# A change to a kernel

A Trainium2 kernel in raw Bass. Each change is traced through the code before it is run; then its result is given, and at the end why.

## The inputs

From the reference program:

~~~python
D_MODEL = 1024
BATCH = 1
SEQ = 256
DEPTH = 2
GRID_W = 64
CTX_LEN = 256
HEAD_DIM = 64
MIX_WIDTH = D_MODEL
RET_WIDTH = MIX_WIDTH // 4
SSD_WIDTH = MIX_WIDTH // 2
NA_WIDTH = MIX_WIDTH - RET_WIDTH - SSD_WIDTH
RET_HEADS = RET_WIDTH // HEAD_DIM
RET_DK = HEAD_DIM
SSD_HEADS = SSD_WIDTH // HEAD_DIM
SSD_HEADDIM = HEAD_DIM
SSD_GROUPS = 2
SSD_STATE = 64
SSD_CONV = 3
NA_HEADS = NA_WIDTH // HEAD_DIM
NA_WIN_ROWS = 8
NA_WIN_COLS = 16
NA_QBLOCK_COLS = 16
NA_KEY_COLS = NA_QBLOCK_COLS + NA_WIN_COLS
SCAN_CHUNK = 128
N_EXPERTS = 16
N_GROUPS = 4
EXPERTS_PER_GROUP = N_EXPERTS // N_GROUPS
TOP_K = 2
D_EXPERT = D_MODEL // 2
ROPE_BASE = 10000.0
EPS = 1e-6
IN_COLS = 4 * RET_WIDTH + 2 * SSD_WIDTH + 2 * SSD_GROUPS * SSD_STATE + 2 * SSD_HEADS + 3 * NA_WIDTH
SSD_XBC = SSD_WIDTH + 2 * SSD_GROUPS * SSD_STATE
SSD_XB = SSD_WIDTH + SSD_GROUPS * SSD_STATE
kernel_name = "hybrid_prefix_retention_ssd_natten_moe"
~~~

The reference program's inputs, by name, type and shape:

~~~text
x: float32 [1, 256, 1024]
c: float32 [1, 1024]
ctx: float32 [1, 256, 1024]
c_ctx: float32 [1024]
w_mod: float32 [2, 1024, 6144]
b_mod: float32 [2, 6144]
norm_mix: float32 [2, 1024]
norm_ffn: float32 [2, 1024]
w_in: float32 [2, 1024, 3088]
w_out: float32 [2, 1024, 1024]
ret_decay_f: float32 [2, 4]
ret_decay_b: float32 [2, 4]
ssd_conv_w: float32 [2, 3, 768]
ssd_conv_b: float32 [2, 768]
ssd_dt_bias_f: float32 [2, 8]
ssd_dt_bias_b: float32 [2, 8]
ssd_a_log_f: float32 [2, 8]
ssd_a_log_b: float32 [2, 8]
ssd_d: float32 [2, 8]
ssd_norm: float32 [2, 512]
na_q_norm: float32 [2, 64]
na_k_norm: float32 [2, 64]
na_rpb: float32 [2, 4, 15, 31]
router_w: float32 [1024, 16]
router_b: float32 [16]
w_gate: float32 [2, 16, 1024, 512]
w_up: float32 [2, 16, 1024, 512]
w_down: float32 [2, 16, 512, 1024]
~~~

## The kernel

This version passes the check below. Parts that the changes do not touch are left out, as marked.

~~~python
from contextlib import ExitStack
import math
import numpy as np
import concourse.bass as bass
from concourse import mybir
F32 = mybir.dt.float32
U32 = mybir.dt.uint32
I32 = mybir.dt.int32
ALU = mybir.AluOpType
ACT = mybir.ActivationFunctionType
AX = mybir.AxisListType
P = 128
D = 1024
KD = D // P
DEPTH = 2
GRID = 64
CTX = 256
SEQ = 256
TOK = CTX + SEQ
NT = TOK // P
HD = 64
# ... lines 22 to 24 left out
NE = 16
FE = 512
# ... lines 27 to 29 left out
IN_PIECES = (("bc_dt", 2048, 272), ("x", 1536, 512), ("ret_qk", 0, 512), ("na_qk", 2320, 512),
             ("ret_vg", 512, 512), ("z", 1024, 512), ("na_v", 2832, 256))
N_IN = len(IN_PIECES) - 1
# ... lines 33 to 40 left out
C_SIN = C_COS + 128
C_TRI = C_SIN + 128
# ... lines 43 to 49 stand in the diff
N_ROWP = 1072
def shape_constants():
    c = np.zeros((P, N_CONST), np.float32)
    u = np.arange(P)[:, None]
    v = np.arange(P)[None, :]
# ... lines 55 to 61 left out
    inv = (1.0 / (10000.0 ** (np.arange(16, dtype=np.float32) / 16))).astype(np.float32)
    for n in range(2):
        t = np.arange(P) + n * P
        for axis, pos in enumerate((t // GRID, t % GRID)):
            ang = pos[:, None].astype(np.float32) * inv
            for half in range(2):
                at = n * 64 + axis * 32 + half * 16
                c[:, C_COS + at:C_COS + at + 16] = np.cos(ang)
                c[:, C_SIN + at:C_SIN + at + 16] = np.sin(ang) * (1 if half else -1)
    i = np.arange(4)
# ... lines 72 to 78 stand in the diff
    es = ExitStack()
    with es:
        sems = {}
        def S(name):
            if name not in sems:
                sems[name] = es.enter_context(nc.semaphore(name))
            return sems[name]
        def per_layer(name, l):
            T = len(tiles(l))
            jobs = in_jobs(l)
            a, d = emptied(jobs, len(jobs))
            table = {
                "mod_pe": mod_units(l), "mod_row": mod_units(l), "in_pe": len(jobs), "in_act": a, "in_dve": d, "out_pe": N_OUT * T, "res_dve": N_OUT * T,
# ... lines 92 to 102 left out
            table.update(dict.fromkeys(("mf_dve", "mb_pool", "diag_pe"), 2 * T))
            table.update(dict.fromkeys(("s_pe", "mx_dve", "p_act", "pt_pe", "pt_dve", "pv_pe"), NA_H * T))
# ... lines 105 to 111 stand in the diff
        def sb(name, *shape):
            return es.enter_context(nc.sbuf_tensor(name, [P, *shape], F32))
        h = sb("h", NT, D)
        featT = sb("featT", KD, TOK)
        tokA = sb("tokA", NT, D)
        ring = sb("ring", 2, SLOT)
        const = sb("const", N_CONST)
        colp = sb("colp", DEPTH, N_COLP)
        condT = sb("condT", KD, 2)
# ... lines 121 to 127 stand in the diff
        pw = sb("pw", 64)
        zero8 = sb("zero8", KD)
# ... lines 130 to 133 left out
        arena = sb("arena", ARENA)
        cursor = [0]
        def carve(*shape):
            n = int(np.prod(shape))
# ... lines 138 to 171 left out
        Pm = carve(2, 512)
# ... lines 173 to 209 left out
        hs = carve(FE)
# ... lines 211 to 225 left out
        aff = carve(NT, NE)
# ... lines 227 to 238 left out
        row2 = carve(2, NT)
        row_i = carve(2, NT).bitcast(U32)
# ... lines 241 to 247 stand in the diff
        def flat(bank, n):
            return ps[:, bank:bank + (n + 511) // 512, :].rearrange("p a b -> p (a b)")[:, 0:n]
        def scan_out(k, g, place, n=1):
            half = NH * HD // 2
            bank, c = divmod((half * g if k == 0 else 2 * half * (1 + g) + half * (k - 1)) + HD * place, 512)
            assert c + HD * n <= 512
            return ps[:, bank, c:c + HD * n]
# ... lines 255 to 259 left out
        def heads(ap, n):
            return ap.rearrange("p (a b) -> p a b", a=n)
# ... lines 262 to 274 left out
        def repeat(ap, n):
            return ap.unsqueeze(1).to_broadcast([P, n, ap.shape[1]])
# ... lines 277 to 284 stand in the diff
            jobs += [("z", "t", t, "A") for t in tiles(l)]
            return jobs
        def emptied(jobs, upto):
            a = sum(j[3] == "A" for j in jobs[:upto])
            return a, upto - a
        def cols_needed(l, piece, t):
            full = l < DEPTH - 1 or t >= 2
            return {"ret_qk": (0 if full else 256, 512), "ret_vg": (0, 512 if full else 256),
                    "z": (0, 512), "na_qk": (0 if full else 256, 512)}[piece]
# ... lines 294 to 301 left out
        def dve_jobs_done(l, name, i):
            jobs = in_jobs(l)
# ... lines 304 to 355 left out
        def use_of(piece):
            kind, l, n = piece
# ... lines 358 to 367 left out
        def sum_order(l):
            T = len(tiles(l))
            return [(n, t) for n in (1, 0) for t in range(T)]
        def backs(l, q, first, n_round):
            T = len(tiles(l))
# ... lines 373 to 396 left out
        rows_in = [nc.dram_tensor(f"ffn_rows{l}", (P * len(tiles(l)), D), F32, kind="Internal").ap() for l in range(DEPTH)]
        rows_out = [nc.dram_tensor(f"expert_rows{l}", (NO_ROW + 1, D), F32, kind="Internal").ap() for l in range(DEPTH)]
        block = es.enter_context(nc.Block())
        @block.sync
        def _(sp):
            sp.dma_start(const[:, :], ins["consts"]).then_inc(S("ld_const"), 16)
            sp.dma_start(condT[:, :, :], ins["condT"]).then_inc(S("ld_cond"), 16)
            def load_tokens():
# ... lines 405 to 411 stand in the diff
                    sp.dma_start(colp[:, l, :], ins["colp"][l]).then_inc(S("ld_colp"), 16)
            def load_static(piece):
                kind, l, n = piece
                w = IN_PIECES[n][2] if kind == "in" else 512
                src = ins[f"w_in{n}"][l] if kind == "in" else ins["w_" + kind][l, n]
                k = slot_of(piece)
                sp.dma_start(slots[k][:, 0:KD * w], src).then_inc(S(f"piece{k}"), 16)
            def layer_rows(l):
                rp = ins["rowp"]
                sp.dma_start(rowp, bass.AP(rp.tensor, l * N_ROWP, [[0, P], [1, N_ROWP]])).then_inc(S("ld_rowp"), 16)
                sp.dma_start(bias.rearrange("p a b c -> p (a b c)"), ins["bias"][l]).then_inc(S("ld_bias"), 16)
            for l in range(DEPTH):
                nt = len(tiles(l))
                mine = [q for q in static_pieces() if l == (max(stream_of(q) - 1, 0) if q[0] == "mod" else q[1])]
                if l > 0:
                    sp.wait_ge(S("up_pe"), (first + R) * NE)
                for m, piece in enumerate(mine):
                    if l > 0 and m == 2:
                        for w in ("h_end0", "h_end1"):
                            sp.wait_ge(S(w), upto(w, l - 1, len(tiles(l - 1)) // 2))
                        layer_rows(l)
                    if before(piece) is not None and not (l > 0 and m < 2):
                        name, ll, value = use_of(before(piece))
                        sp.wait_ge(S(name), upto(name, ll, value))
                    load_static(piece)
                    if piece == ("mod", *STREAMS[l + 1][3]):
                        sp.wait_ge(S("st_pe"), upto("st_pe", l, 6))
                        sp.dma_start(nvw.rearrange("p k c -> p (k c)"), ins[f"w_in{N_IN}"][l]).then_inc(S("ld_nvw"), 16)
# ... lines 440 to 444 left out
                def load_expert(e, c, j):
# ... lines 446 to 448 left out
                    sp.dma_start(slots[slot], w).then_inc(S(f"slot{slot}"), 16)
                sp.wait_ge(S("na_out"), upto("na_out", l, nt))
# ... lines 451 to 453 left out
                for n in range(N_OUT):
                    name, ll, value = use_of(("out", l, n))
                    sp.wait_ge(S(name), upto(name, ll, value))
                load_expert(0, 0, 0)
                load_expert(0, 0, 1)
                sp.wait_ge(S("zero_pool"), 1)
# ... lines 460 to 462 left out
                sp.wait_ge(S("order_dve"), upto("order_dve", l, 1))
                with sp.Fori(1, R * (NE // 2)) as i:
                    for c in range(2):
                        e = sp.value_load(order_i[0:1, bass.ds((i % (NE // 2)) * 2 + c, 1)], min_val=0, max_val=NE - 1)
                        for j, name in enumerate(("gate_pe", "up_pe", "dn_pe")):
                            sp.wait_ge(S(name), first * NE + i * 2 + (c - 1))
                            load_expert(e, c, j)
            sp.wait_ge(S("no_row"), 16 * DEPTH)
            for t in range(2):
                w = ("h_end0", "h_end1")[t]
                sp.wait_ge(S(w), upto(w, DEPTH - 1, 1))
                sp.dma_start(out[P * t:P * t + P, :], h[:, 2 + t, :]).then_inc(S("stored"), 16)
            sp.wait_ge(S("stored"), 32)
        @block.tensor
        def _(pe):
            mm = nc.tensor.matmul
            tr = nc.tensor.transpose
            pe.wait_ge(S("ld_const"), 16)
            def piece(q, w=512):
                return slots[slot_of(q)][:, 0:KD * w].rearrange("p (k c) -> p k c", k=KD)
# ... lines 483 to 489 left out
            def mod_unit(l, u):
                n, c = divmod(u * mod_width(l), 512)
                q = ("mod", *STREAMS[l][n])
                if c == 0:
                    pe.wait_ge(S(f"piece{slot_of(q)}"), landed(q))
# ... lines 495 to 515 left out
            def norm_transpose(l, which, ts, blocks=range(KD)):
# ... lines 517 to 519 left out
                for k in blocks:
# ... lines 521 to 523 left out
                    for j, t in enumerate(ts):
                        i = tr(ps[:, 1 + k % 4, P * t:P * t + P], tokA[:, t, P * k:P * k + P], ident)
                    i.then_inc(S(which + "_tr"), 1)
            def project(l):
                jobs = in_jobs(l)
# ... lines 529 to 538 stand in the diff
                        pe.wait_ge(S("in_act"), upto("in_act", l, a))
                        if d:
                            pe.wait_ge(S("in_dve"), upto("in_dve", l, d))
                    bank = ps[:, n % 4, :]
                    if kind == "f":
                        c = P * (i % 4)
                        lo = 0 if (l < DEPTH - 1 or i != 5) else CTX
                        for k in range(KD):
# ... lines 547 to 556 stand in the diff
                            o = mm(bank[:, lo:hi], featT[:, k, P * i:P * i + P], W[:, k, lo:hi],
                                   start=k == 0, stop=k == KD - 1)
# ... lines 559 to 583 left out
            def turn_na_operands(l):
                jobs = in_jobs(l)
                pe.wait_ge(S("in_dve"), upto("in_dve", l, emptied(jobs, len(jobs))[1]))
                pe.wait_ge(S("ret_evac"), upto("ret_evac", l, NT))
                for t in range(NT):
# ... lines 589 to 592 left out
                    for b in range(0 if full else 2, 4):
                        i = tr(ps[:, 6 + t % 2, P * b:P * b + P], nqk[:, t, P * b:P * b + P], ident)
                    i.then_inc(S("naT_tr"), 1)
            def decay_sums(l):
# ... lines 597 to 599 left out
                for n, (tri, a) in enumerate(((LE, f), (GE, b), (GT, f), (LT, b))):
                    mm(ps[:, 4, 48 * n:48 * n + 48], tri, a, start=True, stop=True)
                mm(ps[:, 4, 192:288], ONE, Aall[:, :, :], start=True, stop=True).then_inc(S("cum_pe"), 1)
            def states(l):
                pe.wait_ge(S("x_evac"), upto("x_evac", l, 5))
                pe.wait_ge(S("ret_evac"), upto("ret_evac", l, NT))
                for n, (d, t) in enumerate(STATE_STEPS):
                    pe.wait_ge(S("vw_dve"), upto("vw_dve", l, n + 1))
                    if n >= 2:
                        pe.wait_ge(S("h_dve"), upto("h_dve", l, n - 1))
                    bank = ps[:, 3 + n % 2, :]
                    for g in range(2):
                        mm(bank[64 * g:64 * g + 64, 0:256], Bt[:, t, 64 * g:64 * g + 64],
                           VW[:, 6 * g:6 * g + 4, :], start=True, stop=True)
                    for r in range(RET_H):
                        i = mm(bank[64 * (r % 2):64 * (r % 2) + 64, 256 + 64 * (r // 2):320 + 64 * (r // 2)],
# ... lines 616 to 620 left out
            def scan_tile(l, n, t):
# ... lines 622 to 635 left out
                for g in range(2):
                    s = slice(64 * g, 64 * g + 64)
                    mm(ps[:, 6 + g, 0:P], BCT[s, 0, c], BCT[s, 1, c], start=True, stop=True)
                for r in range(RET_H):
                    s = slice(64 * (r % 2), 64 * (r % 2) + 64)
                    o = P * (1 + r // 2)
                    i = mm(ps[:, 6 + r % 2, o:o + P], retT[s, 2 + r // 2, c], retT[s, r // 2, c],
                           start=True, stop=True)
                i.then_inc(S("sc_pe"), 1)
                if n > 0:
                    pe.wait_ge(S("comb_dve"), upto("comb_dve", l, n))
                else:
                    pe.wait_ge(S("in_act"), upto("in_act", l, emptied(in_jobs(l), len(in_jobs(l)))[0]))
                for d in dirs_of(t):
                    pe.wait_ge(S("h_dve"), upto("h_dve", l, 6))
                    for g in range(2):
                        s = slice(64 * g, 64 * g + 64)
                        for place in (0, 2):
                            mm(scan_out(1 + d, g, place, 2), BCT[s, 1, c], Hs[s, d, t, HD * place:HD * (place + 2)],
                               start=True, stop=True)
                    for r in range(RET_H):
                        s = slice(64 * (r % 2), 64 * (r % 2) + 64)
                        mm(scan_out(1 + d, r % 2, 4 + r // 2), retT[s, r // 2, c],
# ... lines 659 to 672 left out
                for r in range(RET_H):
                    g, o = r // 2, 256 + 64 * (r % 2)
                    i = mm(scan_out(0, g, 4 + r % 2), Mret[:, r, :], XV[:, t, 384 * g + o:384 * g + o + 64],
# ... lines 676 to 679 left out
            def scan(l):
# ... lines 681 to 684 left out
                mm(ps[:, 6, :], GT, rf[:, 0:4, :], start=True, stop=False)
                mm(ps[:, 6, :], LT, rbk[:, 0:4, :], start=False, stop=True).then_inc(S("seg_pe"), 1)
                states(l)
                for n, t in enumerate(tiles(l)):
                    scan_tile(l, n, t)
            def na_values(l):
                pe.wait_ge(S("ld_nvw"), upto("ld_nvw", l, 16))
                for t in range(NT):
                    for k in range(KD):
                        i = mm(ps[:, 6 + t // 2, 256 * (t % 2):256 * (t % 2) + 256], featT[:, k, P * t:P * t + P], nvw[:, k, :],
                               start=k == 0, stop=k == KD - 1)
                    i.then_inc(S("nv_pe"), 1)
            def attention(l):
                un = att_units(l)
                pe.wait_ge(S("comb_dve"), upto("comb_dve", l, len(tiles(l))))
                def scores(n):
                    t, hd = un[n]
                    s = slice(64 * (hd % 2), 64 * (hd % 2) + 64)
                    keys = TOK if t >= 2 else CTX
                    if n >= 2:
                        pe.wait_ge(S("p_act"), upto("p_act", l, n - 1))
                    lat = t >= 2
                    i = mm(ps[:, n % 2, 0:keys], naT[s, hd // 2, P * t:P * t + P], naT[s, 2 + hd // 2, 0:keys],
                           start=True, stop=not lat)
                    if lat:
                        j = 2 - 2 * (t - 2)
                        pe.wait_ge(S("ld_bias"), upto("ld_bias", l, 16))
                        i = mm(ps[:, n % 2, CTX:TOK], ident, bias[:, hd, j:j + 4, :], start=False, stop=True)
                    i.then_inc(S("s_pe"), 1)
# ... lines 714 to 722 left out
                def values(n):
# ... lines 724 to 731 left out
                    for b in range(nk):
                        i = mm(ps[:, 4 + 2 * (tile % 2), 64 * hd:64 * hd + 64], PT[:, n % 2, b, :],
                               nav[:, b, 64 * hd:64 * hd + 64], start=b == 0, stop=b == nk - 1)
                    i.then_inc(S("pv_pe"), 1)
                N = len(un)
                scores(0)
                for n in range(N):
                    if n + 1 < N:
                        scores(n + 1)
                    if n >= 1:
                        values(n - 1)
                    for u in mod_at(l + 1, "unit", n):
                        mod_unit(l + 1, u)
                    turn(n)
                values(N - 1)
                mod_end(l + 1)
            def output(l):
                ts = tiles(l)
                pe.wait_ge(S("na_out"), upto("na_out", l, len(ts)))
                for k in range(KD):
                    if k >= 2:
                        pe.wait_ge(S("mixT"), upto("mixT", l, k - 1))
                    for t in ts:
                        i = tr(ps[:, 6 + k % 2, P * t:P * t + P], tokA[:, t, P * k:P * k + P], ident)
# ... lines 756 to 760 left out
                for half in range(N_OUT):
                    p = ("out", l, half)
                    pe.wait_ge(S(f"piece{slot_of(p)}"), landed(p))
# ... lines 764 to 773 left out
            def gate_rows(l, which):
# ... lines 775 to 777 left out
                for seg in segs(l):
                    for hf in range(2):
                        i = mm(ps[:, 2 * seg + hf, :], ONE, diag[:, seg, 512 * hf:512 * hf + 512],
                               start=True, stop=True)
                i.then_inc(S(f"row{which}_pe"), 1)
            def router(l):
                ts = tiles(l)
# ... lines 785 to 799 stand in the diff
                    if k == 4:
                        turn_affinities(l)
                    if k >= 4:
                        pe.wait_ge(S("turn_act"), upto("turn_act", l, k - 3))
                    for t in tiles(l):
                        i = tr(ps[:, 4 + k % 4, P * t:P * t + P], featT[:, k, P * t:P * t + P], ident)
                    i.then_inc(S("turn_pe"), 1)
            def places(l):
                pe.wait_ge(S("chosen_dve"), upto("chosen_dve", l, 1))
                n = NE * len(tiles(l))
                mm(ps[:, 3, 0:n], LT, chosen[:, 0:4 * len(tiles(l)), :], start=True, stop=True)
                mm(ps[:, 2, 0:n], ONE, chosen[:, 0:4 * len(tiles(l)), :], start=True, stop=True).then_inc(S("pos_pe"), 1)
            def experts(l):
                ts = tiles(l)
                T = len(ts)
# ... lines 815 to 831 left out
                def wide(r, q, m):
# ... lines 833 to 836 left out
                    W = weights(r, q, m, KD)
# ... lines 838 to 854 left out
                def down(r, q):
# ... lines 856 to 858 left out
                    W = weights(r, q, 2, 4)
# ... lines 860 to 893 left out
            modulation(0)
            for l in range(DEPTH):
                norm_transpose(l, "a", range(NT), range(4 if l == 0 else 0, KD))
                project(l)
                scan(l)
                na_values(l)
                attention(l)
                output(l)
                gate_rows(l, 1)
                norm_transpose(l, "f", tiles(l))
                router(l)
# ... lines 905 to 908 left out
        def _(act):
            A = nc.scalar.activation
            chain = [0]
            def link(ins):
                chain[0] += 1
                ins.then_inc(S("act_chain"), 1)
                act.wait_ge(S("act_chain"), chain[0])
            act.wait_ge(S("ld_cond"), 16)
            act.wait_ge(S("sil_zero"), 1)
            A(silT[:, :, 0:2], condT[:, :, :], ACT.Silu).then_inc(S("sil"), 1)
            def mod_rows(l, units):
                for u in units:
                    act.wait_ge(S("mod_pe"), upto("mod_pe", l, u + 1))
                    A(mod_copy(l, u), mod_row(l, u), ACT.Identity).then_inc(S("mod_row"), 1)
            def square_rows(l, which, ts):
                for t in ts:
# ... lines 925 to 929 left out
                    A(tokA[:, t, :], h[:, t, :], ACT.Square, accum_out=stat[:, t:t + 1]).then_inc(S(which + "_sq"), 1)
# ... lines 931 to 940 left out
            def project(l):
                jobs = in_jobs(l)
                act.wait_ge(S("pad_zero"), upto("pad_zero", l, 1))
                for n, (name, kind, i, eng) in enumerate(jobs):
# ... lines 945 to 951 left out
                    if (name, i) == ("z", tiles(l)[0]):
                        act.wait_ge(S("cum_pe"), upto("cum_pe", l, 1))
                        A(EX, ps[:, 4, 0:288], ACT.Exp).then_inc(S("ex_act"), 1)
                    act.wait_ge(S("in_pe"), upto("in_pe", l, n + 1))
                    bank = ps[:, n % 4, :]
                    if kind == "f":
                        if l < DEPTH - 1 or i != 5:
# ... lines 959 to 964 stand in the diff
                        if i in tiles(l):
                            o = A(tokA[:, i, 0:256], bank[:, 256:512], ACT.Silu)
                        o.then_inc(S("in_act"), 1)
                    else:
                        A(tokA[:, i, 256:768], bank, ACT.Silu).then_inc(S("in_act"), 1)
                    if (name, i) == ("z", tiles(l)[len(tiles(l)) // 2 - 1]):
                        turn_na_operands(l)
            def convolved(l):
                for n, f in enumerate((4, 5, 0, 1, 2, 3)):
                    act.wait_ge(S("conv_dve"), upto("conv_dve", l, n + 1))
                    dst = xT[:, f, :] if f < 4 else BCT[:, f - 4, :]
                    if f == 5 and l == DEPTH - 1:
                        dst = dst[:, CTX:TOK]
                    A(dst, dst, ACT.Silu).then_inc(S("conv_act"), 1)
            def na_norm(l):
                for t in range(NT):
# ... lines 981 to 984 left out
                    A(sq[:, lo:512], nqk[:, t, lo:512], ACT.Square).then_inc(S("na_sq"), 1)
            def turn_scan_operands(l):
                for n, f in enumerate((4, 0, 1, 2, 3)):
# ... lines 988 to 991 left out
                    A(dst, src, ACT.Identity).then_inc(S("x_evac"), 1)
                for t in range(NT):
                    lo = 0 if t in tiles(l) else 2
                    act.wait_ge(S("ret_tr"), upto("ret_tr", l, t + 1))
                    A(retT[:, lo:4, P * t:P * t + P], heads(ps[:, 6 + t % 2, :], 4)[:, lo:4, :],
                      ACT.Identity).then_inc(S("ret_evac"), 1)
            def turn_na_operands(l):
                for t in range(NT):
                    lo = 0 if t in tiles(l) else 2
                    act.wait_ge(S("naT_tr"), upto("naT_tr", l, t + 1))
                    A(naT[:, lo:4, P * t:P * t + P], heads(ps[:, 6 + t % 2, :], 4)[:, lo:4, :],
                      ACT.Identity).then_inc(S("naT_evac"), 1)
            def softplus(l):
                act.wait_ge(S("ld_rowp"), upto("ld_rowp", l, 16))
                A(nA[:, :, :], heads(rowp[:, R_DEC:R_DEC + 24], 2), ACT.Exp).then_inc(S("nA_act"), 1)
                act.wait_ge(S("dt_abs"), upto("dt_abs", l, 1))
                link(A(dta[:, :, :], dta[:, :, :], ACT.Exp, scale=-1.0))
                A(dta[:, :, :], dta[:, :, :], ACT.Ln, bias=1.0).then_inc(S("dt_ln"), 1)
            def scan(l):
                act.wait_ge(S("seg_pe"), upto("seg_pe", l, 1))
                A(Eret[:, :, :], heads(ps[:, 6, :], 4), ACT.Exp).then_inc(S("e_act"), 1)
                for n in range(len(STATE_STEPS)):
                    mod_rows(l + 1, mod_at(l + 1, "state", n))
                def decays(n):
# ... lines 1016 to 1019 left out
                    A(E[:, :, :], heads(flat(6, 1024), SSD_H), ACT.Exp).then_inc(S("e_act"), 1)
# ... lines 1021 to 1034 left out
            def na_values(l):
                for b in range(NT // 2):
                    act.wait_ge(S("nv_pe"), upto("nv_pe", l, 2 * b + 2))
                    A(nav[:, 2 * b:2 * b + 2, :], heads(ps[:, 6 + b, :], 2), ACT.Identity).then_inc(S("nv_act"), 1)
            def attention(l):
                for n, (t, hd) in enumerate(att_units(l)):
# ... lines 1041 to 1044 left out
                    A(Pm[:, n % 2, 0:keys], ps[:, n % 2, 0:keys], ACT.Exp, bias=nmx[:, n:n + 1],
                      accum_out=nsum[:, n:n + 1]).then_inc(S("p_act"), 1)
                    mod_rows(l + 1, mod_at(l + 1, "unit", n))
            def mixT(l):
                ts = tiles(l)
                lo, hi = P * ts[0], P * ts[-1] + P
                for k in range(KD):
                    act.wait_ge(S("mix_tr"), upto("mix_tr", l, k + 1))
                    A(featT[:, k, lo:hi], ps[:, 6 + k % 2, lo:hi], ACT.Identity).then_inc(S("mixT"), 1)
            def gate_rows(l, which):
                act.wait_ge(S(f"row{which}_pe"), upto(f"row{which}_pe", l, 1))
                for seg in segs(l):
                    A(grow[:, seg, :], flat(2 * seg, 1024), ACT.Identity).then_inc(S(f"row{which}"), 1)
# ... lines 1058 to 1068 stand in the diff
                act.wait_ge(S("turn_act"), upto("turn_act", l, KD))
                act.dma_start(rows_in[l].rearrange("(t p) d -> p t d", p=P), tokA[:, ts[0]:NT, :]
                              ).then_inc(S("f_stored"), 16)
            def experts(l):
                T, t0 = len(tiles(l)), tiles(l)[0]
                act.wait_ge(S("f_stored"), upto("f_stored", l, 16))
                A(tokA[:, t0:NT, :].rearrange("p t (k c) -> p (t k) c", c=P), repeat(ONE, T * KD), ACT.Identity, scale=0.0
                  ).then_inc(S("acc_zero"), 1)
                first, R = load_rounds(act, l)
                def turned_x(r, u):
# ... lines 1079 to 1081 left out
                    A(XT[:, u % 2, :, :], heads(flat(5, 1024), KD), ACT.Identity).then_inc(S("xT_act"), 1)
                def silu(r, q):
# ... lines 1084 to 1087 left out
                    A(hs[:, 0:n], ps[:, 0, 0:n], ACT.Silu).then_inc(S("hs_act"), 1)
                def turned_h(r, q):
# ... lines 1090 to 1093 left out
                    A(hT[:, 0:n, :], heads(ps[:, 2, 0:P * n], n), ACT.Identity).then_inc(S("hT_act"), 1)
# ... lines 1095 to 1139 left out
        def _(dve):
            V = nc.vector
            chain = [0]
            def link(ins):
                chain[0] += 1
                ins.then_inc(S("dve_chain"), 1)
                dve.wait_ge(S("dve_chain"), chain[0])
            def after(ins, name, l, n):
                ins.then_inc(S(name), 1)
# ... lines 1149 to 1179 left out
            def norm_evac(l, which):
                m = 0 if which == "a" else 1
                dve.wait_ge(S("modA"), upto("modA", l + m, 1))
                for k in range(1, KD, 2):
                    dve.wait_ge(S(which + "_tr"), upto(which + "_tr", l, k + 1))
                    for seg in (segs(l) if which == "f" else [0, 1]):
                        c = slice(CTX * seg, CTX * seg + CTX)
                        i = V.tensor_scalar(featT[:, k, c], ps[:, 1 + k % 4, c], modA[:, l, m, k, seg:seg + 1],
                                            mod[:, l, 24 * m + k, seg:seg + 1], ALU.mult, ALU.add)
                    i.then_inc(S(which + "_evac_dve"), 1)
            def project(l):
                jobs = in_jobs(l)
                for n, (name, kind, i, eng) in enumerate(jobs):
                    if eng != "D":
# ... lines 1194 to 1200 stand in the diff
                        dve.wait_ge(S("in_dve"), upto("in_dve", l, 1))
                        V.scalar_tensor_tensor(dta[:, :, :], dtr[:, :, :], -1.0, dtr[:, :, :], ALU.mult, ALU.max
# ... lines 1203 to 1207 left out
                    V.tensor_copy(dst[:, i, lo:hi], bank[:, lo:hi]).then_inc(S("in_dve"), 1)
                    if (name, i) == ("na_qk", NT - 1):
                        log_decays(l)
                        ret_triangle(l)
                        na_squares(l)
# ... lines 1213 to 1219 stand in the diff
                    w = [colp[:, l, L_CW + 3 * f + j:L_CW + 3 * f + j + 1] for j in range(3)]
                    src = [xpad[:, f, sg, j:j + CTX] for j in range(3)]
# ... lines 1222 to 1226 left out
            def na_squares(l):
                ts = tiles(l)
                for t in range(NT):
                    lo = 0 if t in ts else 4
                    dve.wait_ge(S("na_sq"), upto("na_sq", l, t + 1))
                    V.tensor_reduce(rs[:, t, lo:8], heads(sq, 8)[:, lo:8, :], AX.X, ALU.add
# ... lines 1233 to 1268 left out
            def chunk_weights(l):
# ... lines 1270 to 1273 left out
                T = heads(EX[:, 192:288], 2 * NT)
# ... lines 1275 to 1279 left out
            def states(l):
# ... lines 1281 to 1287 left out
                for n, (d, t) in enumerate(STATE_STEPS):
# ... lines 1289 to 1292 left out
                    bank = ps[:, 3 + n % 2, 0:384]
                    new = Hs[:, d, STATE_NEXT[d, t], :]
                    if n < 2:
                        V.tensor_copy(new, bank).then_inc(S("h_dve"), 1)
                    else:
# ... lines 1298 to 1303 left out
                        V.tensor_tensor(new, new, bank, ALU.add).then_inc(S("h_dve"), 1)
# ... lines 1305 to 1337 left out
            def scan_tail(l, n):
# ... lines 1339 to 1342 left out
                V.tensor_tensor(y2s, ys, heads(tokA[:, t, 256:768], 2), ALU.mult).then_inc(S("yz_dve"), 1)
# ... lines 1344 to 1371 left out
            def attention(l):
# ... lines 1373 to 1393 left out
                N = len(un)
# ... lines 1395 to 1407 left out
            def residual(l):
# ... lines 1409 to 1412 left out
                for t in ts:
                    for half in range(N_OUT):
                        c = slice(512 * half, 512 * half + 512)
                        dve.wait_ge(S("out_pe"), upto("out_pe", l, n + 1))
                        link(V.tensor_tensor(Pm[:, n % 2, :], grow[:, t // 2, c], ps[:, 4 + n % 2, :], ALU.mult))
                        V.tensor_tensor(h[:, t, c], h[:, t, c], Pm[:, n % 2, :], ALU.add).then_inc(S("res_dve"), 1)
                        n += 1
            def route(l):
                ts = tiles(l)
                T = len(ts)
                t0 = ts[0]
# ... lines 1424 to 1433 stand in the diff
                a, b, c, d = fl(g1), fl(g2), fl(g3), fl(g4)
                e = [s4[:, :, j] for j in range(4)]
# ... lines 1436 to 1464 left out
            def assign(l):
                ts = tiles(l)
                T, t0 = len(ts), ts[0]
# ... lines 1468 to 1501 left out
            def experts(l):
                ts = tiles(l)
                T, t0 = len(ts), ts[0]
# ... lines 1505 to 1530 left out
                def product(r, q):
# ... lines 1532 to 1536 left out
                    V.tensor_tensor(hp[:, 0:n], hs[:, 0:n], ps[:, 1, 0:n], ALU.mult).then_inc(S("hp_dve"), 1)
# ... lines 1538 to 1543 left out
                def rows_of_round(r):
                    STEPS = 18
                    counted = [0]
                    def step(ins):
                        counted[0] += 1
                        ins.then_inc(S("row_steps"), 1)
# ... lines 1550 to 1574 left out
                def add_rows(n_round, lo, hi):
                    for q in range(lo, hi):
# ... lines 1577 to 1580 left out
                        V.scalar_tensor_tensor(tokA[:, t0 + t, :], back[q % 4], gate2[:, n, t0 + t:t0 + t + 1],
                                               tokA[:, t0 + t, :], ALU.mult, ALU.add).then_inc(S("acc_dve"), 1)
                dve.wait_ge(S("row1"), upto("row1", l, len(segs(l))))
                dve.wait_ge(S("acc_zero"), upto("acc_zero", l, 1))
# ... lines 1585 to 1631 left out
        def _(pool):
            G = nc.gpsimd
            chain = [0]
            def link(ins):
                chain[0] += 1
                ins.then_inc(S("pool_chain"), 1)
                pool.wait_ge(S("pool_chain"), chain[0])
            def rsqrt(v, n):
                return G.tensor_tensor(v, v, pw[:, 0:n], ALU.pow)
            def rope(l):
                for n, t in enumerate((2, 3)):
# ... lines 1643 to 1654 left out
                    G.tensor_tensor(v, a, b, ALU.add).then_inc(S("rope"), 1)
# ... lines 1656 to 1683 left out
            def scan_tail(l, n):
# ... lines 1685 to 1687 left out
                G.tensor_tensor(dx.rearrange("p (g h) c -> p g h c", g=2),
                                ssd(XV[:, t, :], HD).rearrange("p g (h c) -> p g h c", h=4),
                                spread2(heads(rowp[:, R_D:R_D + SSD_H], 2), HD), ALU.mult).then_inc(S("dx_pool"), 1)
                pool.wait_ge(S("gn_ms"), upto("gn_ms", l, n + 1))
                rsqrt(stat2[:, 16:21], 5).then_inc(S("gn_rs"), 1)
            def experts(l):
                ts = tiles(l)
                T, t0 = len(ts), ts[0]
# ... lines 1696 to 1706 left out
                pool.wait_ge(S("row1_pe"), upto("row1_pe", l, 1))
                with pool.Fori(0, R) as n_round:
# ... lines 1709 to 1718 left out
                    for q, (n, t) in enumerate(sum_order(l)):
# ... lines 1720 to 1722 left out
                        G.indirect_dma_start(back[q % 4], None, rows_out[l],
                                             bass.IndirectOffsetOnAxis(row_i[:, n, t0 + t:t0 + t + 1], 0)
                                             ).then_inc(S(f"back{q % 4}"), 16)
                for n in range(0, T, 2):
                    pool.wait_ge(S("ffn_dve"), upto("ffn_dve", l, n + 1))
# ... lines 1728 to 1733 stand in the diff
            for l in range(DEPTH):
                ts = tiles(l)
# ... lines 1736 to 1738 left out
                for c in (0, CTX + 1):
                    i = G.memset(xpad[:, :, :, c:c + 1], 0.0)
# ... lines 1741 to 1804 left out
def kernel(**inputs):
# ... lines 1806 to 1809 left out
    ins = {k[3:]: nc.dram_tensor(k, v.shape, mybir.dt.from_np(v.dtype), kind="ExternalInput").ap()
# ... lines 1811 to 1815 left out
~~~

## The check

Each version is built for the chip and then run in the instruction-level simulator with its race detector on. The run must end, and the outputs must be finite and agree with the reference within bounds. A version can fail by a data race, a semaphore race, a deadlock, NaN or inf, wrong values, a read of memory that it has not written, or a refusal by the build. The simulator fills memory that was never written with NaN and refuses most reads of bytes that still belong to an earlier tile.

## Change 1, to the kernel above

~~~diff
--- before.py
+++ after.py
@@ -43,7 +43,7 @@
 C_IOTA = C_TRI + 16
 C_TOK = C_IOTA + P
 C_FOLD = C_TOK + 4
-N_CONST = C_FOLD + 2
+N_CONST = C_FOLD + 32
 L_BMOD, L_NMIX, L_NFFN, L_CW, L_CB = 0, 48, 56, 64, 82
 N_COLP = 88
 R_DTB, R_DEC, R_D, R_NQK, R_NORM = 0, 16, 40, 48, 560
@@ -72,7 +72,7 @@
     c[:, C_TRI:C_TRI + 16] = (i[None, :] < i[:, None]).reshape(1, 16)
     c[:, C_IOTA:C_IOTA + P] = v
     c[:, C_TOK:C_TOK + 4] = u + P * i[None, :]
-    c[:, C_FOLD:C_FOLD + 2] = u % 32 == np.arange(2)[None, :]
+    c[:, C_FOLD:C_FOLD + 32] = u % 32 == np.arange(32)[None, :]
     return c
 def trunk(nc, ins, out):
     x, ctx_in = ins["x"], ins["ctx"]
@@ -105,7 +105,7 @@
             table.update({"turn_pe": KD, "turn_act": KD, "f_stored": 16, "chosen_dve": 1, "pos_pe": 1, "rounds_dve": 1, "order_dve": 1})
             table.update(dict.fromkeys(("mod_turned", "mod_evac", "modA", "a_ms", "a_rs", "f_ms", "f_rs", "pad_zero", "na_ms", "na_rs",
                                         "dt_abs", "dt_ln", "nA_act", "loga", "cum_pe", "ex_act", "row0_pe",
-                                        "row1_pe", "rt_pe", "rt_act", "rt_tr", "acc_zero"), 1))
+                                        "row1_pe", "rt_pe", "rt_act", "rt_tr", "rt_sig", "acc_zero"), 1))
             return table[name]
         def upto(name, l, n):
             return n + sum(per_layer(name, m) for m in range(l))
@@ -121,7 +121,7 @@
         silT = sb("silT", KD, 32)
         mod = sb("mod", DEPTH, 48, 2)
         modA = sb("modA", DEPTH, 2, KD, 2)
-        rw = sb("rw", KD, NE)
+        rw = sb("rw", KD + 1, NE)
         rb = sb("rb", NE)
         stat = sb("stat", 24)
         stat2 = sb("stat2", 24)
@@ -241,7 +241,9 @@
         few = carve(12)
         gathered = [Xg[:, 0, :], diag[:, 0, :]]
         back = [gathered[0], diag[:, 1, :], Yb[:, 0, :], XT[:, 0, :, :].rearrange("p k c -> p (k c)")]
-        affT = hs[0:NE, :]
+        affT = hs
+        dtT = Pm[:, 1, :]
+        FOLD16 = const[:, C_FOLD + 16:C_FOLD + 32]
         ps = es.enter_context(nc.psum_tensor("ps", [P, 8, 512], F32))
         ident = const[:, C_ID:C_ID + P]
         LE, GT, GE, LT, ONE = (const[:, c:c + P] for c in (C_LE, C_GT, C_GE, C_LT, C_ONE))
@@ -277,8 +279,9 @@
         def tiles(l):
             return list(range(NT)) if l < DEPTH - 1 else [2, 3]
         def in_jobs(l):
-            jobs = [("bc_dt", "f", 4, "A"), ("bc_dt", "f", 5, "A"), ("bc_dt", "dt", 0, "D")]
-            jobs += [("x", "f", f, "A") for f in range(4)]
+            jobs = [("bc_dt", "f", 4, "A"), ("bc_dt", "f", 5, "A"), ("bc_dt", "dt", 0, "A")]
+            jobs += [("x", "f", 0, "A"), ("fold", "fold", 0, "D")]
+            jobs += [("x", "f", f, "A") for f in range(1, 4)]
             jobs += [("ret_qk", "t", t, "D") for t in range(NT)]
             jobs += [("na_qk", "t", t, "D") for t in range(NT)]
             jobs += [("ret_vg", "t", t, "A") for t in range(NT)]
@@ -405,7 +408,7 @@
                 sp.dma_start(h[:, 0:2, :], ctx_in.rearrange("(t p) d -> p t d", p=P)).then_inc(S("ld_h0"), 16)
                 sp.dma_start(h[:, 2:4, :], x.rearrange("(t p) d -> p t d", p=P)).then_inc(S("ld_h1"), 16)
             def load_rest():
-                sp.dma_start(rw[:, :, :], ins["router_w"].rearrange("(k p) e -> p k e", p=P)).then_inc(S("ld_rw"), 16)
+                sp.dma_start(rw[:, 1:KD + 1, :], ins["router_w"].rearrange("(k p) e -> p k e", p=P)).then_inc(S("ld_rw"), 16)
                 rbt = ins["router_b"]
                 sp.dma_start(rb[:, :], bass.AP(rbt.tensor, 0, [[0, P], [1, NE]])).then_inc(S("ld_rb"), 16)
                 for l in range(DEPTH):
@@ -529,10 +532,11 @@
                 pe.wait_ge(S("a_evac"), upto("a_evac", l, KD // 2))
                 pe.wait_ge(S("a_evac_dve"), upto("a_evac_dve", l, KD // 2))
                 for n, (name, kind, i, _) in enumerate(jobs):
-                    p = [q[0] for q in IN_PIECES].index(name)
-                    w = IN_PIECES[p][2]
-                    W = piece(("in", l, p), w)
-                    if n == 0 or jobs[n - 1][0] != name:
+                    if kind != "fold":
+                        p = [q[0] for q in IN_PIECES].index(name)
+                        w = IN_PIECES[p][2]
+                        W = piece(("in", l, p), w)
+                    if n == 0 or jobs[n - 1][0] != name and kind != "fold":
                         pe.wait_ge(S(f"piece{slot_of(('in', l, p))}"), landed(("in", l, p)))
                     if n >= 4:
                         a, d = emptied(jobs, n - 3)
@@ -547,10 +551,13 @@
                             o = mm(bank[:, lo:TOK], W[:, k, c:c + P], featT[:, k, lo:TOK],
                                    start=k == 0, stop=k == KD - 1)
                     elif kind == "dt":
+                        for k in range(KD):
+                            g = 32 * (k % 4)
+                            o = mm(bank[g:g + 32, :], W[:, k, 240:272], featT[:, k, :], start=k < 4, stop=k >= 4)
+                    elif kind == "fold":
+                        pe.wait_ge(S("in_act"), upto("in_act", l, emptied(jobs, 3)[0]))
                         for t in range(NT):
-                            for k in range(KD):
-                                o = mm(bank[:, 16 * t:16 * t + 16], featT[:, k, P * t:P * t + P], W[:, k, 256:272],
-                                       start=k == 0, stop=k == KD - 1)
+                            o = mm(bank[:, 16 * t:16 * t + 16], dtT[:, P * t:P * t + P], FOLD16, start=True, stop=True)
                     else:
                         lo, hi = cols_needed(l, name, i)
                         for k in range(KD):
@@ -785,15 +792,17 @@
                 pe.wait_ge(S("f_evac"), upto("f_evac", l, KD // 2))
                 pe.wait_ge(S("f_evac_dve"), upto("f_evac_dve", l, KD // 2))
                 pe.wait_ge(S("ld_rw"), 16)
+                pe.wait_ge(S("rw_zero"), 1)
                 pe.wait_ge(S("row1"), upto("row1", l, len(segs(l))))
                 for k in range(KD):
-                    i = mm(ps[0:NE, 0, P * ts[0]:TOK], rw[:, k, :], featT[:, k, P * ts[0]:TOK],
-                           start=k == 0, stop=k == KD - 1)
+                    g = 32 * (k % 4)
+                    i = mm(ps[g:g + 32, 0, P * ts[0]:TOK], rw[:, k:k + 2, :], featT[:, k, P * ts[0]:TOK],
+                           start=k < 4, stop=k >= 4)
                 i.then_inc(S("rt_pe"), 1)
             def turn_affinities(l):
                 pe.wait_ge(S("rt_act"), upto("rt_act", l, 1))
                 for t in tiles(l):
-                    i = tr(ps[:, 1, NE * t:NE * t + NE], affT[:, P * t:P * t + P], ident[0:NE, 0:NE])
+                    i = mm(ps[:, 1, NE * t:NE * t + NE], affT[:, P * t:P * t + P], FOLD16, start=True, stop=True)
                 i.then_inc(S("rt_tr"), 1)
             def turn_back(l):
                 for k in range(KD):
@@ -959,6 +968,8 @@
                             A(xpad[:, i, :, 1:CTX + 1], heads(bank, 2), ACT.Identity).then_inc(S("in_act"), 1)
                         else:
                             A(xpad[:, i, 1, 1:CTX + 1], bank[:, CTX:TOK], ACT.Identity).then_inc(S("in_act"), 1)
+                    elif kind == "dt":
+                        A(dtT, bank, ACT.Identity).then_inc(S("in_act"), 1)
                     elif name == "ret_vg":
                         o = A(ret(XV[:, i, :], HD).rearrange("p g (j c) -> p j g c", j=2),
                               bank[:, 0:256].rearrange("p (j g c) -> p j g c", j=2, g=2), ACT.Identity)
@@ -1058,11 +1069,17 @@
             def affinities(l):
                 ts = tiles(l)
                 act.wait_ge(S("rt_pe"), upto("rt_pe", l, 1))
-                A(affT[:, P * ts[0]:TOK], ps[0:NE, 0, P * ts[0]:TOK], ACT.Sigmoid).then_inc(S("rt_act"), 1)
+                A(affT[:, P * ts[0]:TOK], ps[:, 0, P * ts[0]:TOK], ACT.Identity).then_inc(S("rt_act"), 1)
+            def sigmoids(l):
+                ts = tiles(l)
+                act.wait_ge(S("rt_tr"), upto("rt_tr", l, 1))
+                A(aff[:, ts[0]:NT, :], heads(ps[:, 1, NE * ts[0]:NE * NT], len(ts)), ACT.Sigmoid).then_inc(S("rt_sig"), 1)
             def turn_back(l):
                 ts = tiles(l)
                 act.wait_ge(S("f_tr"), upto("f_tr", l, KD))
                 for k in range(KD):
+                    if k == 4:
+                        sigmoids(l)
                     act.wait_ge(S("turn_pe"), upto("turn_pe", l, k + 1))
                     A(tokA[:, ts[0]:NT, P * k:P * k + P], heads(ps[:, 4 + k % 4, :], NT)[:, ts[0]:NT, :],
                       ACT.Identity).then_inc(S("turn_act"), 1)
@@ -1194,7 +1211,7 @@
                         continue
                     dve.wait_ge(S("in_pe"), upto("in_pe", l, n + 1))
                     bank = ps[:, n % 4, :]
-                    if kind == "dt":
+                    if kind == "fold":
                         dve.wait_ge(S("ld_rowp"), upto("ld_rowp", l, 16))
                         V.tensor_tensor(dtr.rearrange("p (t d) h -> p t (d h)", t=NT), heads(bank[:, 0:64], NT),
                                         repeat(rowp[:, R_DTB:R_DTB + 16], NT), ALU.add).then_inc(S("in_dve"), 1)
@@ -1213,7 +1230,7 @@
                         chunk_weights(l)
             def convolve(l):
                 for n, f in enumerate((4, 5, 0, 1, 2, 3)):
-                    dve.wait_ge(S("in_act"), upto("in_act", l, n + 1))
+                    dve.wait_ge(S("in_act"), upto("in_act", l, n + 1 + (n >= 2)))
                     full = l < DEPTH - 1 or f != 5
                     dst = heads(xT[:, f, :] if f < 4 else BCT[:, f - 4, :], 2)
                     sg = slice(0, 2) if full else slice(1, 2)
@@ -1424,10 +1441,9 @@
                 dve.wait_ge(S("ld_rb"), 16)
                 V.memset(key[:, 0:1], 2.0 ** 20)
                 V.memset(key[:, 1:2], 2.0 ** 19)
-                dve.wait_ge(S("rt_tr"), upto("rt_tr", l, 1))
+                dve.wait_ge(S("rt_sig"), upto("rt_sig", l, 1))
                 se = sel.rearrange("p (t g) e -> p t (g e)", t=NT)[:, t0:NT, :]
                 af = aff[:, t0:NT, :]
-                link(V.tensor_copy(af, heads(ps[:, 1, NE * t0:NE * NT], T)))
                 link(V.tensor_tensor(se, af, repeat(rb[:, :], T), ALU.add))
                 s4 = sel[:, 4 * t0:4 * NT, :]
                 fl = lambda v: v.rearrange("p t g -> p (t g)")[:, 4 * t0:4 * NT]
@@ -1728,6 +1744,7 @@
                     G.tensor_tensor(h[:, t0 + n, :], h[:, t0 + n, :], tokA[:, t0 + n, :], ALU.add
                                     ).then_inc(S("h_end0"), 1)
             G.memset(silT[:, :, :], 0.0).then_inc(S("sil_zero"), 1)
+            G.memset(rw[:, 0, :], 0.0).then_inc(S("rw_zero"), 1)
             G.memset(zero8[:, :], 0.0).then_inc(S("zero_pool"), 1)
             link(G.memset(pw[:, :], -0.5))
             pool.wait_ge(S("ld_const"), 16)
~~~

### Trace

1. Hunks in order.
- `N_CONST`, `c[:, C_FOLD:...]`: the fold table grows from 2 to 32 columns.
- `per_layer`: `rt_sig` is added with value 1.
- `rw` becomes `KD + 1` blocks.
- `affT = hs` (128 partitions), `dtT = Pm[:, 1, :]`, `FOLD16` = fold columns 16..31.
- `in_jobs`: dt goes to "A", a fold job on "D" follows x 0.
- Load of `rw` into blocks 1..8.
- PE project: fold case, dt in four quadrants, fold matmuls.
- PE router: four quadrants of bank 0, wait on `rw_zero`; `turn_affinities` becomes a matmul into bank 1.
- ACT: dt evacuation into `dtT`; `affinities` copies; `sigmoids` reads bank 1, writes `aff`.
- DVE: `kind == "fold"`, convolve wait shift, `rt_sig` wait, copy to `aff` removed.
- Pool: memset of `rw[:, 0, :]`.

2. Fold table. Column j is 1 where u % 32 == j. Columns 0 and 1 keep their old values, so a use of the first two is unchanged. `FOLD16[p, j]` is 1 for p = 16+j, 48+j, 80+j, 112+j. Growth is 120 bytes for `const` and 64 for `rw`; the total cannot be formed.

3. dt job, n = 2, bank 2. Trip k = 0: g = 0, stationary `W[:, 0, 240:272]`, 32 columns within width 272, output `bank[0:32, :]`, start. k = 1, 2, 3 open at 32, 64, 96. k = 4 returns to g = 0 without start; k = 7 ends g = 96. Does one start clear another group's bits? The Trainium skill (PSUM page) gives the zero region as the bank times the quadrants written, and each group has its own quadrant. Each 2 KiB output fits the bank, and starts at 0/32/64/96 are legal column tiles. Rows g+0..15 hold products of the last B/C columns, rows g+16..31 hold the dt columns 256..271. Everything is written, all finite.

4. ACT copies the whole bank into `dtT` and raises `in_act` to 3, after `in_pe` reaches 3. Fold, n = 4, bank 0: the general wait is `emptied(jobs, 1)` = (1, 0), so job 0 has left bank 0. The extra wait is `emptied(jobs, 3)[0]` = 3, which covers the dt copy. For t = 0, output `bank[:, 0:16]` = sum over partitions of `dtT[p, token] * FOLD16[p, j]`, which is the four partial sums of dt column j. t = 3 writes 48:64. DVE reads `bank[:, 0:64]` after `in_pe` 5, in the old layout. The values agree up to fp32 rounding.

5. Does the fold trip damage the piece variables? `W`, `p` keep the x piece and fold does not use `W`. The condition parses as n == 0 or (name differs and not fold), so n = 4 skips the wait. At n = 5 the previous name is "fold", so the x piece wait is repeated on a value already met. n = 8 names ret_qk and waits for its own piece.

6. Bank reuse after the shift. n = 6 takes bank 2 and waits for `emptied(jobs, 3)` = (3, 0): dt copied. n = 8 takes bank 0 and waits for `emptied(jobs, 5)` = (4, 1): DVE has read the fold. The last jobs are computed the same way, and the table's a, d come from `emptied(jobs, len(jobs))`, so layer 1 offsets move with them.

7. Convolve waits. ACT order is f4, f5, dt, x0, x1, x2, x3, giving 1..7. The code's n = 0, 1 give 1, 2; n = 2 gives 2+1+1 = 4 (x0); n = 5 gives 7 (x3). All match. In `project`, DVE's `in_dve` wait of 1 still names its first job, now the fold.

8. Can a cycle arise among the three? PE's fold needs ACT's third job, whose input is PE job 2. DVE's fold needs PE job 4. ACT's softplus needs `dt_abs`, from DVE after the fold. Its placement is in left-out lines. Placed anywhere between the dt copy and the first `ret_vg` copy, no cycle: x0 at n = 3 needs no emptying and fold needs only `in_act` 3. PE n = 5..7 need only ACT's 2, 3, 4.

9. `dtT` bytes. By the name `Pm`, these bytes are otherwise written in attention by ACT and in `residual` by DVE. Layer 1's dt copy comes after `in_pe`, which comes after `a_evac` of rows built from the finished h, so the earlier residual writes lie behind it. PE's read ends before fold's `in_pe`, which ACT passes at later jobs, before attention writes Pm. Whether arena carving lays Pm over xpad or another project buffer stands in left-out lines; the printed lines show no such overlap.

10. Positions of pieces. `use_of` is also left out. If it takes the last job index of a name, x gives 8 and is right. No printed line shows another form.

11. Router. k = 0: `rw[:, 0:2, :]` is zeros and weight 0; k = 7: `rw[:, 7:9, :]` is weights 6 and 7, within nine blocks. Rows g+16..31 accumulate weight k times feature block k. Rows g+0..15 mix weight k-1, finite and multiplied by 0 in the fold. Who writes block 0? The pool memset, and PE waits `rw_zero` 1 and `ld_rw` 16, on disjoint blocks 1..8. The memset is before the layer loop and waits on nothing later. The stationary operand is 2 x 16 contiguous, 32 columns, partition taken from dim 0.

12. `affinities` reads all 128 partitions of bank 0, all four quadrants written, columns from 128·ts[0]. For layer 1 only 256:512 are written and only t = 2, 3 are read. The copy is linear, so sigmoid after the fold is right; sigmoid before it would not have been. `affT` now covers 128 partitions of hs; the later hs write by `silu` lies behind the rt_tr, rt_sig, chosen chain.

13. `turn_affinities` at PE k == 4 waits for `rt_act`, then writes bank 1. Bank 1's gate rows were evacuated (`row1`) and its norm blocks too (`f_evac`). ACT at k == 4 waits for `rt_tr` after copying k = 0..3. PE issued those four transposes and the fold matmuls without needing `turn_act` beyond values ACT already gave. No deadlock.

14. `sigmoids` reads bank 1 columns 16·t0..64 while PE writes banks 4..7, so no collision. DVE no longer touches bank 1 here; it waits `rt_sig` upto 1 and reads `aff`. The removed wait on `rt_tr` is carried through ACT's. Bank 1 is next written in experts, behind `chosen_dve`. ACT's write of `aff` in layer 1 is behind layer 0's readers through the h chain. The key memsets precede a linked instruction on the same in-order engine.

15. Weighing. No printed line shows a fault. The riskiest new access is ACT's write of `dtT` and PE's read of it, closed by `pe.wait_ge(S("in_act"), upto("in_act", l, emptied(jobs, 3)[0]))`; the residue is the arena layout and `use_of`, unseen. The forecast is a pass.

Verdict before the run: it passes the check (chance of passing: 85 in 100).

### Result

The version failed with a data race.

~~~text
PsumBankConflict: PSUM bank conflict (core 0): Activation READ(ps) and the earlier PE WRITE(ps) both use PSUM bank 3, partitions 0-31, and nothing orders them: the earlier instruction is PE instruction #332 and engine Activation is only synchronized with PE instructions through #325.
Prior Instruction I-767 :  PE Matmult out=[dt.float32@ps_set+1856:[[4096, 64], [1, 64]]] in=[dt.float32@arena_set+24408:[[30368, 128], [1, 64]], dt.float32@arena_set+384:[[30368, 128], [1, 64]]] start_tensor_calc=True stop_tensor_calc=True tile_size=(128, 64) tile_position=(0, 0) 
Current Instruction I-4839 : ACT Activation wait:S[in_pe]>=24 out=[dt.float32@tokA_set+3328:[[4096, 128], [1, 512]]] in=[dt.float32@ps_set+1536:[[4096, 128], [1, 512]], 0, 1, 0] func=ActivationFunctionType.Silu  update:S[in_act]++1
~~~

## Trying a fix

The message names an Activation Silu read of bank 3 (offset 1536) waiting `in_pe` >= 24, and PE matmul #332, which writes offset 1856, bank 3 column 320. That matmul is `states`, r = 2, on an even step. Activation is synchronised with PE only through #325. The added `("fold", "fold", 0, "D")` makes layer 0's jobs 24, so the last z job moves from n = 22, bank 2, to n = 23, bank 3. `states` waits for x, retention and weight evacuations, not for that z; the full `in_act` wait comes only in `scan_tile`. A repair must put all z evacuations before `states` first writes. Its head serves every step and leaves the rotation alone. In layer 1 the z jobs use banks 0 and 1; bank 3's last job is evacuated before them.

~~~diff
--- before.py
+++ after.py
@@ -611,4 +611,5 @@
                 pe.wait_ge(S("x_evac"), upto("x_evac", l, 5))
                 pe.wait_ge(S("ret_evac"), upto("ret_evac", l, NT))
+                pe.wait_ge(S("in_act"), upto("in_act", l, emptied(in_jobs(l), len(in_jobs(l)))[0]))
                 for n, (d, t) in enumerate(STATE_STEPS):
                     pe.wait_ge(S("vw_dve"), upto("vw_dve", l, n + 1))
~~~

The wait places every Activation read of the projection banks before PE writes bank 3. The new risk is a cycle: ACT's last z copies follow its `turn_na_operands`. PE's transposes for them use bank 6 and must precede the `seg_pe` matmuls there, which ACT reads after `project`; those precede `states`, so a cycle is unlikely. The larger risk is a second fault in the router or in layer 1, including unseen arena overlaps, which this early failure hid. Chance of passing: 77 in 100.

The patched version passed the check.

The pass confirms that the race was the missing order before `states`, and it shows no cycle; the patched version was not run on a chip. The patch cures the fault and keeps the change. In layer 1 it also holds `states` behind z reads of banks 0 and 1, which `states` never writes, so "A repair must put all z evacuations before `states` first writes" asks too much there. A wait for layer 0 alone looks sufficient. That was not run, and it rests on left-out lines for the order between layer 1's last bank 3 read and `states`. The forecast's "which ACT reads after `project`" rests on left-out lines. Its "use bank 6" is true of the even tiles only: `6 + t % 2` puts the odd tiles in bank 7.

## Why change 1 failed

The deciding rule, from the message and the Trainium skill's PSUM page, is that two engines on one bank and quadrant need an order. That page says hardware does not arbitrate, so a chip can raise `PSUM_COLLISION` and return bad data. PE can also overwrite z before ACT reads it: in the message the PE write is the earlier instruction and the Silu read the later one.

Before the change the last z lay in a bank that `states` never writes, so the wait in `scan_tile`'s `else` was early enough for it.

The trace in hindsight. Step 6 went wrong. It ran n = 6 and n = 8 and closed with "The last jobs are computed the same way". That covers reuse inside the four-bank ring, where a later job waits for an earlier one, but the last four jobs have no later job to wait for them. Their bank numbers after the shift were never computed, and `states`, which writes bank 3 next in the printed lines, was visited by no step.

The printed code gave enough to raise the doubt. `in_jobs(0)` now has 3 + 1 + 1 + 3 + 16 = 24 entries (tiles 0 to 3 for each of ret_qk, na_qk, ret_vg and z make 16), and the printed waits of `states` name no `in_act`. Only a left-out line could still have ordered the two, and the message shows that none does. Step 15's "No printed line shows a fault" is therefore false, and so is its forecast of a pass. It ranked `dtT` as the riskiest access, in which the runs show no fault.

To carry over. When a job is added to, removed from or moved in a list that rotates through PSUM banks by `n % 4`, recompute the banks of the last four jobs in every layer. For each, find the wait that orders its evacuation before the next phase's first write to that bank.
